# A change to a kernel

A Trainium2 kernel in raw Bass. Each change is traced through the code before it is run; then its result is given, and at the end why.

## The inputs

From the reference program:

~~~python
D_MODEL = 1024
BATCH = 1
SEQ = 512
DEPTH = 1
DEC_BATCH = 8
DEC_SEQ = 8
PAST_LEN = 256
PAGE_SIZE = 128
N_HEADS = 8
N_KV = 2
GROUP = N_HEADS // N_KV
HEAD_DIM = 64
ATTN_W = N_HEADS * HEAD_DIM
KV_W = N_KV * HEAD_DIM
CMP_LEN = 32
CMP_STRIDE = 16
SEL_LEN = 64
N_SEL = 8
WINDOW = 512
Q_BLOCK = 128
FORCE_BONUS = 1000.0
CONV_CH = D_MODEL // 2
CONV_WIDTH = 31
D_FF = 2816
FFN_CONV_WIDTH = 3
IN_W = ATTN_W + 6 * KV_W + 3 * N_HEADS + 2 * CONV_CH + 2 * D_MODEL
EPS = 1e-6
NEG = -1e30
TINY = 1e-30
kernel_name = "nsa_conformer_gated_hybrid_step"
~~~

The reference program's inputs, by name, type and shape:

~~~text
x_prompt: float32 [1, 512, 1024]
x_sample: float32 [8, 8, 1024]
cache_kv: float32 [1, 20, 128, 4, 2, 64]
state_kv_win: float32 [1, 8, 256, 2, 2, 64]
state_conv: float32 [1, 8, 30, 512]
state_ffn: float32 [1, 8, 2, 5632]
page_table: int32 [8, 2]
norm_mix_pre: float32 [1, 1024]
norm_mix_post: float32 [1, 1024]
norm_ffn_pre: float32 [1, 1024]
norm_ffn_post: float32 [1, 1024]
w_in: float32 [1, 1024, 4376]
w_phi_k: float32 [1, 2048, 64]
b_phi_k: float32 [1, 64]
w_phi_v: float32 [1, 2048, 64]
b_phi_v: float32 [1, 64]
w_attn_out: float32 [1, 512, 1024]
conv_w: float32 [1, 31, 512]
conv_b: float32 [1, 512]
conv_ln_g: float32 [1, 512]
conv_ln_b: float32 [1, 512]
w_conv_out: float32 [1, 512, 1024]
w_out: float32 [1, 1024, 1024]
w_up: float32 [1, 1024, 5632]
ffn_conv_w: float32 [1, 3, 5632]
ffn_conv_b: float32 [1, 5632]
w_down: float32 [1, 2816, 1024]
~~~

## The kernel

This version passes the check below. Parts that the changes do not touch are left out, as marked.

~~~python
from contextlib import ExitStack
import concourse.bass as bass
from concourse import mybir
F32 = mybir.dt.float32
F32R = mybir.dt.float32r
BF16 = mybir.dt.bfloat16
I32 = mybir.dt.int32
ALU = mybir.AluOpType
ACT = mybir.ActivationFunctionType
AX = mybir.AxisListType
P = 128
D = 1024
KT = D // P
SEQ = 512
DB, DT = 8, 8
NS = DB * DT
NT = SEQ + NS
TT = 5
HALF = NT // 2
PAST = 256
PAGE = 128
NPG = DB * PAST // PAGE
HEADS, KVH, G, HD = 8, 2, 4, 64
CL, CS = 32, 16
NCP = (SEQ - CL) // CS + 1
NCS = (PAST + DT - CL) // CS + 1
CC_T = SEQ + DB * PAST
NCALL = (CC_T - CL) // CS + 1
CH = 512
CT = CH // P
CW = 31
HIST = CW - 1
SB_S = HIST + DT
EXT = HIST + SEQ + DB * SB_S
FF = 2816
FT = FF // P
# ... lines 37 to 39 left out
EPS = 1e-6
# ... lines 41 to 47 left out
ROWS = [P] * 4 + [NS]
# ... lines 49 to 52 left out
P_GPRE = P_CB + CT
P_GFFN = P_GPRE + KT
P_LNG = P_GFFN + KT
P_LNB = P_LNG + CT
P_ALL = P_LNB + CT
# ... lines 58 to 63 left out
S_MRG = S_G0 + KT
S_OUT = S_MRG + KT
S_UP = S_OUT + KT
S_DOWN = S_UP + 2 * FT
S_END = S_DOWN + FT
KV_SLOT = (2, 3, 0, 4, 1, 5)
# ... lines 70 to 77 left out
AHEAD = 1
# ... lines 79 to 84 left out
def raw_value(s):
    return 16 * sum(slot_dmas(x) for x in range(s % 2, s + 1, 2))
UNITS = [(4 + hf, 0, g, c) for hf in range(2) for c in (0, 1, 2) for g in range(KVH)]
# ... lines 88 to 105 left out
def width(n):
    q, _, _, c = UNITS[n]
    return (q + 1) * P if q < 4 else (DB * NCS if c == 0 else PAST + NS)
def build_layer(nc, x_prompt, x_sample, cache_kv, state_kv_win, state_conv, state_ffn, page_table,
# ... lines 110 to 115 left out
    with ctx:
        base = (nc.sbuf_base + 63) // 32 * 32
        def at(name, shape, dt, col):
            return nc.alloc_sbuf_tensor_at(name, shape, dt, offset=base + 4 * col)
        A = 0
        B = A + 2 * KT * NT
        C = B + 6 * 1024
        DD = C + 4 * NT
        E = DD + 6 * NT
        FV = E + TT * 768
        GK = FV + NPG * P
        H = GK + 2 * DB * PAST
        I = H + NPG * P
        J = I + 4096 + 2 * CC_T + 2 * 768
        K = J + CT * EXT + CT * NT + 8
        zh = at("zh", [P, KT, NT], F32R, A)
        zl = at("zl", [P, KT, NT], F32R, A + KT * NT)
        sq_x = at("sq_x", [P, TT, D], F32, A)
        raw = at("raw", [P, 2, 1024], F32, B)
        wh = at("wh", [P, 2, 1024], F32R, B + 2048)
        wl = at("wl", [P, 2, 1024], F32R, B + 4096)
# ... lines 137 to 154 left out
        probs = at("probs", [P, 3, 512], F32, I + 4608)
        cprod = at("cprod", [P, 3, NT], F32, I + 4608)
        probs3 = at("probs3", [P, 512], F32, J + 2880)
        probs_at = [probs[:, 0, :], probs[:, 1, :], probs[:, 2, :], probs3[:, :]]
        pT = at("pT", [P, 3, 512], F32, I + 6144)
        pcT = at("pcT", [NCP, 2, HEADS, P], F32, I + 7680)
        sc = at("sc", [P, HEADS, NCP], F32, I + 9728)
        se = at("se", [P, HEADS, NCP], F32, I + 9728 + 256)
        sm = at("sm", [P, HEADS, NCP], F32, I + 9728 + 512)
        ext = at("ext", [P, CT, EXT], F32, J)
# ... lines 165 to 182 stand in the diff
        u = at("u", [P, 2, UEXT], F32, C + 2 * FT * NT)
        U2 = C + 2 * FT * NT + (2 * UEXT + 7) // 8 * 8
        cv = at("cv", [P, 2, CEXT], F32, U2)
        hs = at("hs", [P, NT], F32, U2 + 2 * CEXT)
        ulast = at("ulast", [P, 2 * FT, 18], F32, U2 + 2 * CEXT + NT)
        assert U2 + 2 * CEXT + NT + 2 * FT * 18 <= K - TT * D
        fb = at("fb", [P, TT, D], F32, A)
        ustage = at("ustage", [18, 2 * FF], F32, A + 2 * KT * NT - 2 * FF)
        junk2 = at("junk2", [P, 4, D], F32, A + TT * D)
        gpost2 = at("gpost2", [P, D], F32, C + 2 * FT * NT)
        junk3 = at("junk3", [P, D], F32, C + 2 * FT * NT + D)
        used = [K]
        def small(name, shape, dt=F32):
            cols = 1
            for d in shape[1:]:
                cols *= d
            if dt == BF16:
                cols = (cols + 1) // 2
# ... lines 201 to 203 left out
        ident = small("ident", [P, P])
# ... lines 205 to 214 left out
        par = small("par", [P, P_ALL])
        bphi = small("bphi", [P, 2])
        ss = small("ss", [P, TT])
        ssh = small("ssh", [P, 2, TT])
        rstd = small("rstd", [P, TT])
# ... lines 220 to 235 left out
        sfT = small("sfT", [P, 2 * FT, 2 * DB])
        pT_at = [pT[:, 0, :], pT[:, 1, :], pT[:, 2, :], pT3[:, :]]
        assert base + 4 * used[0] <= nc.sbuf_usable_end, (base + 4 * used[0], nc.sbuf_usable_end)
        ps = ctx.enter_context(nc.psum_tensor("ps", [P, 8, 512], F32))
        pf = ps[:, :, :].rearrange("p b n -> p (b n)")
        LO = 512 - HALF
        def pair(q, a=0, b=NT, m=P):
            return pf[0:m, 1024 * q + LO + a:1024 * q + LO + b]
        def sem(name):
            return ctx.enter_context(nc.semaphore(name))
        raw_in = [sem("raw_in0"), sem("raw_in1")]
        hi_done = sem("hi_done")
        lo_done = sem("lo_done")
        slot_used = sem("slot_used")
# ... lines 250 to 333 left out
        c_step = sem("c_step")
        m_attn = sem("m_attn")
        m_sig = sem("m_sig")
        m_mul = sem("m_mul")
        m_sum = sem("m_sum")
        m_hi = sem("m_hi")
        m_ok = sem("m_ok")
# ... lines 341 to 352 stand in the diff
        sq3 = sem("sq3")
        rs3_step = sem("rs3_step")
        rs3 = sem("rs3")
        xn2 = sem("xn2")
        z2_full = sem("z2_full")
        z2_hi = sem("z2_hi")
        z2_ok = sem("z2_ok")
# ... lines 360 to 386 left out
        xs_v = x_sample.rearrange("b t d -> (b t) d")
# ... lines 388 to 392 left out
        winp_v = win_prompt[0, 0].rearrange("t a g h -> t (a g h)")
        wins_v = win_sample[0].rearrange("b t a g h -> b t (a g h)")
        rawk = raw[:, :, :].rearrange("p s (k n) -> p s k n", n=P)
        whk = wh[:, :, :].rearrange("p s (k n) -> p s k n", n=P)
        wlk = wl[:, :, :].rearrange("p s (k n) -> p s k n", n=P)
# ... lines 398 to 403 stand in the diff
                return w, ext[:, c, l:l + SEQ], yc[:, c, 0:SEQ]
            return (w, ext[:, c, HIST + SEQ:EXT].rearrange("p (b t) -> p b t", t=SB_S)[:, :, l:l + DT],
                    yc[:, c, SEQ:NT].rearrange("p (b t) -> p b t", t=DT))
        block = ctx.enter_context(nc.Block())
        @block.sync
        def _(sp):
            for i in range(4):
                sp.dma_start(x[:, i, :], x_prompt[0, i * P:(i + 1) * P, :]).then_inc(x_in[i], 16)
            sp.dma_start(x[0:NS, 4, :], xs_v).then_inc(x_in[4], 16)
            def ring_free(s):
                sp.wait_ge(hi_done, s - 1)
                sp.wait_ge(lo_done, s - 1)
            def col_tile(s, v, c0, n=P):
# ... lines 417 to 419 left out
                sp.dma_start(dst, v[:, :, c0:c0 + n]).then_inc(raw_in[s % 2], 16)
# ... lines 421 to 425 left out
            for r in range(G):
                s = S_Q + r
                ring_free(s)
                for g in range(KVH):
                    c0 = (g * G + r) * HD
                    sp.dma_start(rawk[:, s % 2, :, g * HD:(g + 1) * HD], w_in_v[:, :, c0:c0 + HD])\
                      .then_inc(raw_in[s % 2], 16)
            col_tile(S_GATE, w_in_v, OFF_GATE, 24)
            for m in range(KT):
                col_tile(S_G1 + m, w_in_v, OFF_MRG + D + m * P)
            for m in range(KT):
                col_tile(S_G0 + m, w_in_v, OFF_MRG + m * P)
            for m in range(KT):
                s = S_MRG + m
                ring_free(s)
                for g in range(KVH):
# ... lines 442 to 450 stand in the diff
            with sp.Fori(0, FT) as i:
                for j in range(2):
                    b = (S_UP + j) % 2
                    c1 = sp.snap((i + 1) * P + j * FF)
                    split = sp.snap(2 * i + (S_UP + j - 1))
                    sp.wait_ge(lo_done, split)
                    sp.dma_start(rawk[:, b], w_up_v[:, :, bass.ds(c1 - P, P)]).then_inc(raw_in[b], 16)
            for half in range(2):
                for kc in range(FT // 2):
                    s = S_DOWN + half * (FT // 2) + kc
                    ring_free(s)
                    sp.dma_start(rawc[:, s % 2], w_down_v[:, 2 * kc:2 * kc + 2, half * 512:(half + 1) * 512])\
                      .then_inc(raw_in[s % 2], 16)
            for i in range(TT):
                sp.wait_ge(y_ok, i + 1)
                dst = y_prompt[0, i * P:(i + 1) * P, :] if i < 4 else ys_v
                sp.dma_start(dst, x1[0:ROWS[i], i, :]).then_inc(y_out, 16)
            sp.wait_ge(y_out, 16 * TT)
        @block.gpsimd
        def _(pool):
            pool.sem_inc(h_mul, AHEAD)
# ... lines 472 to 544 left out
            for l in range(1, CW):
# ... lines 546 to 548 left out
                nc.gpsimd.tensor_tensor(yc[:, CT - 1, :], yc[:, CT - 1, :], cprod[:, l % 3, :], ALU.add)\
                    .then_inc(conv_3, 1)
            pool.wait_ge(gsel_ok, 1)
            for n, (q, r, g, c) in enumerate(UNITS):
                pool.wait_ge(rinv_ok, n + 1)
                gate = gtok[:, q, c * HEADS + g * G + r:c * HEADS + g * G + r + 1] if q < 4 \
# ... lines 555 to 574 stand in the diff
                pool.wait_ge(act_ok, i + 1)
                nc.gpsimd.tensor_tensor(hs[:, 0:SEQ], cv[:, 0, 0:SEQ], cv[:, 1, 0:SEQ], ALU.mult)\
                    .then_inc(h_mul, 1)
                nc.gpsimd.tensor_tensor(
                    hs[:, SEQ:NT].rearrange("p (b t) -> p b t", t=DT),
                    cv[:, 0, SEQ:CEXT].rearrange("p (b t) -> p b t", t=DT + 2)[:, :, 2:DT + 2],
                    cv[:, 1, SEQ:CEXT].rearrange("p (b t) -> p b t", t=DT + 2)[:, :, 2:DT + 2],
                    ALU.mult).then_inc(h_mul, 1)
            pool.wait_ge(h_ok, FT + AHEAD)
            pool.dma_start(gpost2[:, :], g_ffn_post[0].partition_broadcast(P)).then_inc(gp2_in, 16)
# ... lines 585 to 592 left out
        def _(act):
            for counted in (u_ev[0], u_ev[1]):
                act.sem_inc(counted, AHEAD)
# ... lines 596 to 604 left out
            def hi(s):
                act.wait_ge(raw_in[s % 2], raw_value(s))
                if s >= 2:
                    act.wait_ge(slot_used, s - 1)
                n = KT * 24 if s == S_GATE else 1024
                nc.scalar.copy(wh[:, s % 2, 0:n], raw[:, s % 2, 0:n]).then_inc(hi_done, 1)
            for t in range(TT + 1):
                if t < TT:
                    m = ROWS[t]
                    act.wait_ge(x_in[t], 16)
                    nc.scalar.activation(sq_x[0:m, t, :], x[0:m, t, :], ACT.Square,
                                         accum_out=ss[0:m, t:t + 1]).then_inc(sq_done, 1)
# ... lines 617 to 627 left out
            for k in range(KT):
                act.wait_ge(z_full, k + 1)
                nc.scalar.activation(zh[:, k, :], pf[:, 1024 * (k % 4):1024 * (k % 4) + NT], ACT.Copy,
                                     scale=par[:, P_GPRE + k:P_GPRE + k + 1]).then_inc(zhi_ok, 1)
# ... lines 632 to 746 left out
            for n in range(NU + 7):
# ... lines 748 to 754 left out
                if 0 <= m < NU and m % 2:
                    q, _, _, c = UNITS[m]
# ... lines 757 to 785 left out
                for h in range(2):
                    c = n - LN_SQ[h]
                    if 0 <= c < CT:
                        act.wait_ge(ln_xc, CT * h + c + 1)
                        cols = slice(h * HALF, (h + 1) * HALF)
# ... lines 791 to 794 left out
                if n == LN_SWISH:
                    for c in range(CT):
                        act.wait_ge(ln_xn, c + 1)
                        nc.scalar.activation(lnsq[:, c, :], yc[:, c, :], ACT.Silu,
                                             bias=par[:, P_LNB + c:P_LNB + c + 1],
                                             scale=par[:, P_LNG + c:P_LNG + c + 1]).then_inc(silu_ok, 1)
# ... lines 801 to 813 left out
                    act.wait_ge(m_sum, m - 1)
                nc.scalar.activation(ms[:, m % 2, 0, :], g0_at[m], ACT.Sigmoid).then_inc(m_sig, 1)
            act.wait_ge(kv_out, 16 * (4 * 2 + 1 + DB))
            gate_0(0)
            gate_0(1)
            for m in range(KT):
# ... lines 820 to 827 stand in the diff
                else:
                    act.wait_ge(slot_used, s_end)
# ... lines 830 to 865 stand in the diff
                    b = (S_UP + j) % 2
                    act.wait_ge(raw_in[b], 16 * i + raw_value(S_UP + j + 2))
                    act.wait_ge(slot_used, 2 * i + (S_UP + j + 1))
                    nc.scalar.copy(wh[:, b, :], raw[:, b, :]).then_inc(hi_done, 1)
                    act.wait_ge(cv_step, 6 * i + AHEAD)
                    nc.scalar.copy(u[:, j, 2:2 + SEQ], pair(j, 0, SEQ)).then_inc(u_ev[j], 1)
                    nc.scalar.copy(u[:, j, 2 + SEQ:UEXT].rearrange("p (b t) -> p b t", t=DT + 2)[:, :, 2:DT + 2],
                                   pair(j, SEQ, NT).rearrange("p (b t) -> p b t", t=DT)).then_inc(u_ev[j], 1)
                act.wait_ge(cv_step, 6 * i + 3 + AHEAD)
                nc.scalar.activation(cv[:, 0, :], cv[:, 0, :], ACT.Gelu_apprx_tanh).then_inc(act_ok, 1)
            for kc in range(FT // 2):
                hi(S_DOWN + kc + 2)
                for q in range(2 * kc, min(2 * kc + 2, 11)):
                    act.wait_ge(ul_t, q + 1)
                    nc.scalar.copy(ustage[:, q * 512:(q + 1) * 512], ps[0:18, 5 + q % 3, :]).then_inc(ul_ev, 1)
# ... lines 881 to 898 left out
        def _(dve):
            def lo(s):
                dve.wait_ge(hi_done, s + 1)
                n = KT * 24 if s == S_GATE else 1024
                nc.vector.tensor_tensor(wl[:, s % 2, 0:n], raw[:, s % 2, 0:n], wh[:, s % 2, 0:n].bitcast(F32),
                                        ALU.subtract).then_inc(lo_done, 1)
# ... lines 905 to 1033 left out
            for n in range(NU + 7):
# ... lines 1035 to 1042 left out
                if 0 <= m < NU and m % 2 == 0:
                    q, _, _, c = UNITS[m]
# ... lines 1045 to 1071 left out
                for h in range(2):
                    cols = slice(h * HALF, (h + 1) * HALF)
# ... lines 1074 to 1083 left out
                if 0 <= c < CT:
                    dve.wait_ge(ln_step, 2)
                    cols = slice(c * NT // CT, (c + 1) * NT // CT)
                    nc.vector.reciprocal(lnv[:, cols], lnv[:, cols]).then_inc(ln_step, 1)
                for c in range(CT):
                    if n == LN_NORM + c:
# ... lines 1090 to 1092 left out
                        nc.vector.tensor_tensor(yc[:, c, :], yc[:, c, :], lnv[:, :], ALU.mult).then_inc(ln_xn, 1)
                for q in (3, 2, 1, 0, 4, 5):
                    if n == LAST[q] + 6:
                        dve.wait_ge(oh_ok, place(q) + 1)
                        if q < 4:
                            nc.vector.tensor_tensor(
                                ol[:, :, q * P:(q + 1) * P], ps[:, 6, :].rearrange("p (r t) -> p r t", r=G),
                                oh[:, :, q * P:(q + 1) * P].bitcast(F32), ALU.subtract).then_inc(ol_ok, 1)
                        else:
                            t0 = SEQ + (q - 4) * (NS // 2)
                            nc.vector.tensor_tensor(
                                ol[:, :, t0:t0 + NS // 2].rearrange("p r (b t) -> p b r t", t=DT),
                                ps[:, 6, 0:P].rearrange("p (b r t) -> p b r t", r=G, t=DT),
                                oh[:, :, t0:t0 + NS // 2].bitcast(F32).rearrange("p r (b t) -> p b r t", t=DT),
                                ALU.subtract).then_inc(ol_ok, 1)
            for c in range(CT):
# ... lines 1109 to 1115 stand in the diff
                dve.wait_ge(m_sig, m + 1)
                dve.wait_ge(m_attn, m + 1)
                nc.vector.tensor_tensor(ms[:, m % 2, 0, :], ms[:, m % 2, 0, :], pair(2 * (m % 2)), ALU.mult)\
                    .then_inc(m_mul, 1)
                dve.wait_ge(slot_used, S_MRG + m + 1)
                if m >= 2:
                    dve.wait_ge(m_sum, m - 1)
                nc.vector.tensor_tensor(ms[:, m % 2, 1, :], g1[:, m, :], pair(2 * (m % 2) + 1), ALU.mult)\
                    .then_inc(m_mul, 1)
                lo(S_MRG + m + 2)
                dve.wait_ge(m_sum, m + 1)
                nc.vector.tensor_copy(mh[:, m, :], msum[:, m % 2, :]).then_inc(m_hi, 1)
# ... lines 1128 to 1135 stand in the diff
                cols = slice(half * 512, (half + 1) * 512)
                nc.vector.tensor_tensor(out[0:m, i, cols], ps[0:m, (half * TT + i) % 8, :], gain[0:m, cols],
                                        ALU.mult).then_inc(done, 1)
            def first_half(sq, pre):
                dve.wait_ge(sq, TT)
                nc.vector.tensor_scalar(ssh[:, 0, 0:4], ssh[:, 0, 0:4], 1.0 / D, EPS, ALU.mult, ALU.add)\
                    .then_inc(pre, 1)
                nc.vector.tensor_scalar(ssh[0:NS, 0, 4:5], ssh[0:NS, 0, 4:5], 1.0 / D, EPS, ALU.mult, ALU.add)\
                    .then_inc(pre, 1)
            def mean_square(i, sq, pre, step):
                m = ROWS[i]
                dve.wait_ge(sq, TT + i + 1)
                dve.wait_ge(pre, 2)
                nc.vector.scalar_tensor_tensor(ss[0:m, i:i + 1], ssh[0:m, 1, i:i + 1], 1.0 / D, ssh[0:m, 0, i:i + 1],
                                               ALU.mult, ALU.add).then_inc(step, 1)
                dve.wait_ge(step, 2 * i + 1)
                nc.vector.reciprocal(ss[0:m, i:i + 1], ss[0:m, i:i + 1]).then_inc(step, 1)
            def add_normed(i, src, rs, ev, ok):
                m = ROWS[i]
                dve.wait_ge(rs, i + 1)
# ... lines 1156 to 1196 stand in the diff
                for j in range(2):
                    b = (S_UP + j) % 2
                    dve.wait_ge(hi_done, 2 * i + (S_UP + j + 3))
                    nc.vector.tensor_tensor(wl[:, b, :], raw[:, b, :], wh[:, b, :].bitcast(F32), ALU.subtract)\
                        .then_inc(lo_done, 1)
                    t = i + FT * j
                    hist = u[:, j, 2 + SEQ:UEXT].rearrange("p (b t) -> p b t", t=DT + 2)
                    dve.wait_ge(cv_step, 6 * i + 3 * j + AHEAD)
                    nc.vector.tensor_scalar(hist[:, :, 0:2],
                                            sfT[:, bass.ds(t, 1), :].rearrange("p o (b t) -> p (o b) t", t=2),
                                            1.0, None, ALU.mult).then_inc(u_hist, 1)
                    dve.wait_ge(u_ev[j], 2 * i + 2 + AHEAD)
                    nc.vector.tensor_scalar(ulast[:, bass.ds(t, 1), 0:2], u[:, j:j + 1, SEQ:SEQ + 2], 1.0, None,
                                            ALU.mult).then_inc(u_kept, 1)
                    nc.vector.tensor_scalar(
                        ulast[:, bass.ds(t, 1), 2:18].rearrange("p o (b t) -> p (o b) t", t=2),
                        hist[:, :, DT:DT + 2], 1.0, None, ALU.mult).then_inc(u_kept, 1)
                    if j == 0:
                        dve.wait_ge(h_mul, 2 * i + AHEAD)
# ... lines 1216 to 1238 left out
            for t in range(TT + 1):
# ... lines 1240 to 1242 left out
                if t >= 1:
                    add_normed(t - 1, fb, rs4, d_ev, y_ok)
        @block.tensor
        def _(pe):
            def three(out, a, b, start, stop):
                (ah, al), (bh, bl) = a, b
                nc.tensor.matmul(out, ah, bh, start=start, stop=False)
                nc.tensor.matmul(out, ah, bl, start=False, stop=False)
                return nc.tensor.matmul(out, al, bh, start=False, stop=stop)
            def tile(q, slot, k0, kn, src, m=P, view=None, halves=(0, 1)):
# ... lines 1253 to 1264 stand in the diff
            nc.tensor.transpose(ps[:, 6, 0:P], par_raw[:, 0, :], ident[:, :])
            nc.tensor.transpose(ps[:, 6, P:2 * P], par_raw[:, 1, :], ident[:, :])
            m = P_ALL - 2 * P
            nc.tensor.transpose(ps[:, 6, 2 * P:P_ALL], par_raw[0:m, 2, :], ident[0:m, 0:m]).then_inc(par_t, 1)
            def turn_x(src, full, taken):
                for k in range(KT):
                    if k == 3:
                        pe.wait_ge(par_ok, 2)
                    if k >= 4:
                        pe.wait_ge(taken, k - 3)
                    for i in range(TT):
                        c0 = 1024 * (k % 4) + i * P
                        mm = nc.tensor.transpose(pf[:, c0:c0 + ROWS[i]], src[0:ROWS[i], i, k * P:(k + 1) * P],
                                                 ident[0:ROWS[i], 0:ROWS[i]])
                    mm.then_inc(full, 1)
                pe.wait_ge(taken, KT)
# ... lines 1281 to 1283 left out
            for hf in range(2):
                for c in range(CT):
                    mm = nc.tensor.transpose(ps[:, 4 + hf, c * 120:(c + 1) * 120],
                                             scv[0:120, hf, c * P:(c + 1) * P], ident[0:120, 0:120])
                mm.then_inc(scv_t, 1)
            def past(n):
# ... lines 1290 to 1295 left out
                for j, c0 in enumerate((0, 128, 256, 512)):
                    mm = nc.tensor.transpose(ps[:, 4 + n % 4, j * P:(j + 1) * P], page[:, n % 2, c0:c0 + P],
                                             ident[:, :])
                mm.then_inc(past_t, 1)
            def compress(j, t0=0, t1=CL):
# ... lines 1301 to 1306 left out
                for t in range(t0, t1):
                    mm = nc.tensor.matmul(ps[:, 4, 0:NCALL], phi[:, t, :],
# ... lines 1309 to 1312 left out
            def state_rows():
                for c in range(CT):
                    mm = nc.tensor.transpose(ps[0:HIST, 5, c * P:(c + 1) * P], ext[:, c, SEQ:SEQ + HIST], ident[:, :])
                mm.then_inc(cst_t, 1)
                for q, (b0, nb) in enumerate(SEQ_GROUPS):
                    if q == 2:
                        pe.wait_ge(cmp_ok, 2)
                    for c in range(CT):
                        c0 = HIST + SEQ + b0 * SB_S
                        mm = nc.tensor.transpose(ps[0:nb * SB_S, (6, 7, 4)[q], c * P:(c + 1) * P],
                                                 ext[:, c, c0:c0 + nb * SB_S], ident[:, :])
                    mm.then_inc(cst_t, 1)
            def kv_rows(i):
# ... lines 1326 to 1332 left out
                for j in range(6):
                    c0 = (6 if i < 4 else 4) * 512 + j * P
                    mm = nc.tensor.transpose(pf[0:ROWS[i], c0:c0 + P], kvT[:, KV_SLOT[j], i * P:i * P + ROWS[i]], ident[:, :])
# ... lines 1336 to 1483 left out
            def values(p):
# ... lines 1485 to 1491 left out
                if q < 4:
# ... lines 1493 to 1498 left out
                    for j in range(q + 1):
                        for rows, pt, v0 in heads:
                            mm = nc.tensor.matmul(ps[rows, 6, cols], ktok[:, j, v0:v0 + HD], pt[:, j * P:(j + 1) * P],
# ... lines 1502 to 1526 left out
            for n in range(NU + 6):
# ... lines 1528 to 1548 left out
                for h in range(2):
                    cols = slice(h * HALF, (h + 1) * HALF)
                    if n == LN_MEAN[h]:
# ... lines 1552 to 1559 left out
                        for c in range(CT):
                            mm = nc.tensor.matmul(ps[:, 7, 0:HALF], mean_w[:, :], yc[:, c, cols],
                                                  start=(c == 0), stop=(c == CT - 1))
                        mm.then_inc(ln_mean, 1)
                    if n == LN_VAR[h]:
# ... lines 1565 to 1570 left out
                        for c in range(CT):
                            mm = nc.tensor.matmul(ps[:, 7, 0:HALF], mean_w[:, :], lnsq[:, c, cols],
                                                  start=(c == 0), stop=(c == CT - 1))
                        mm.then_inc(ln_var, 1)
# ... lines 1575 to 1577 left out
            pe.wait_ge(ln_step, 2)
            def attn_out(m):
                s = S_MRG + m
                pe.wait_ge(lo_done, s + 1)
                if m >= 2:
                    pe.wait_ge(m_mul, 2 * m - 2)
# ... lines 1584 to 1590 stand in the diff
            pe.wait_ge(g0_ev, 2 * KT)
            pe.wait_ge(c_step, 2 * CT)
            conv_out(0)
            conv_out(1)
            for m in range(2, KT):
                attn_out(m)
                conv_out(m)
            def token_major(s0, kn, lhs, lhs_ok, bank4, taken, tile_done, after):
                for half in range(2):
                    for kc in range(kn // 2):
                        s = s0 + half * (kn // 2) + kc
                        pe.wait_ge(lo_done, s + 1)
                        pe.wait_ge(lhs_ok, 2 * kc + 2 + AHEAD)
                        for i in range(TT):
                            bk = half * TT + i
                            if half == 0 and kc == 0 and bk == 4:
                                pe.wait_ge(bank4[0], bank4[1])
                            if kc == 0 and bk >= 8:
                                pe.wait_ge(taken, bk - 8 + 1)
                            for kk in range(2):
                                k = 2 * kc + kk
                                mm = three(ps[0:ROWS[i], bk % 8, :],
                                           (lhs[0][:, k, i * P:i * P + ROWS[i]], lhs[1][:, k, i * P:i * P + ROWS[i]]),
                                           (whc[:, s % 2, kk, :], wlc[:, s % 2, kk, :]), k == 0, k == kn - 1)
                            if half == 1 and kc == kn // 2 - 1 and i < TT - 1:
                                mm.then_inc(tile_done, 1)
# ... lines 1617 to 1638 stand in the diff
                pe.wait_ge(u_kept, 4 * FT)
                for q in range(2 * kc, min(2 * kc + 2, 11)):
                    if q >= 3:
                        pe.wait_ge(ul_ev, q - 2)
                    for t in range(4):
                        mm = nc.tensor.transpose(ps[0:18, 5 + q % 3, t * P:(t + 1) * P], ulast[:, 4 * q + t, :],
                                                 ident[:, :])
                    mm.then_inc(ul_t, 1)
            pe.wait_ge(u_ev[0], 2 * FT + AHEAD)
            pe.wait_ge(u_ev[1], 2 * FT + AHEAD)
# ... lines 1649 to 1672 left out
~~~

## The check

Each version is built for the chip and then run in the instruction-level simulator with its race detector on. The run must end, and the outputs must be finite and agree with the reference within bounds. A version can fail by a data race, a semaphore race, a deadlock, NaN or inf, wrong values, a read of memory that it has not written, or a refusal by the build. The simulator fills memory that was never written with NaN and refuses most reads of bytes that still belong to an earlier tile.

## Change 1, to the kernel above

~~~diff
--- before.py
+++ after.py
@@ -165,18 +165,25 @@
         yc = at("yc", [P, CT, NT], F32, J + CT * EXT + 8)
         lnsq = at("lnsq", [P, CT, NT], F32, J)
         lnv = at("lnv", [P, NT], F32, J + CT * NT)
-        ch = at("ch", [P, CT, NT], F32R, J + CT * EXT + 8)
-        cl = at("cl", [P, CT, NT], F32R, J)
+        ch = at("ch", [P, CT, NT], F32R, GK + 2880)
+        cl_at = [at(f"cl{c}", [P, NT], F32R, col)[:, :] for c, col in enumerate(
+            (GK + 2880 + CT * NT, DD, DD + NT, J - 1536))]
         g0_at = [at(f"g0_{t}", [P, NT], F32, col)[:, :] for t, col in enumerate(
-            (GK, GK + 2048, FV, FV + NT, FV + 2 * NT, GK + NT, GK + 2 * NT, GK + 2048 + NT))]
+            (GK, GK + 4 * NT, FV, FV + NT, FV + 2 * NT, GK + NT, GK + 2 * NT, GK + 3 * NT))]
         mh = at("mh", [P, KT, NT], F32R, I + KT * NT)
         ml = at("ml", [P, KT, NT], F32R, I)
         ms = at("ms", [P, 2, 2, NT], F32, E)
         msum = at("msum", [P, 2, NT], F32, E + 4 * NT)
         hb = at("hb", [P, TT, D], F32, FV)
         sf = at("sf", [2 * DB, 2 * FF], F32, C)
-        gpost = at("gpost", [P, D], F32, C + 2 * FF)
-        junk = at("junk", [P, TT, D], F32, A)
+        z2 = at("z2", [P, 2, 2, KT, HALF], F32R, A)
+        wo1 = at("wo1", [P, 2, 2, 1024], F32R, A)
+        wo2 = at("wo2", [P, 2, 2, 1024], F32R, A + 2 * KT * HALF)
+        wo3 = at("wo3", [P, 3, 1024], F32R, FV + TT * D)
+        wo4 = at("wo4", [P, 1024], F32R, E)
+        gpost = at("gpost", [P, D], F32, J - 1536)
+        gffn = at("gffn", [P, D], F32, J - 512)
+        assert FV + TT * D + 3 * 1024 <= I and J - 512 + D <= K - TT * D and C + 2 * FF <= E
         x1 = at("x1", [P, TT, D], F32, K - TT * D)
         hh = at("hh", [P, FT, NT], F32R, C)
         hl = at("hl", [P, FT, NT], F32R, C + FT * NT)
@@ -341,12 +348,12 @@
         x1_in = sem("x1_in")
         sf_in = sem("sf_in")
         gp_in = sem("gp_in")
+        gf_in = sem("gf_in")
         o_ev = sem("o_ev")
         sf_t = sem("sf_t")
         sf_ok = sem("sf_ok")
         o_tile = sem("o_tile")
         o_sq = sem("o_sq")
-        rs2_pre = sem("rs2_pre")
         rs2_step = sem("rs2_step")
         rs2 = sem("rs2")
         x1_ok = sem("x1_ok")
@@ -398,6 +405,25 @@
         rawc = raw[:, :, :].rearrange("p s (k n) -> p s k n", n=512)
         whc = wh[:, :, :].rearrange("p s (k n) -> p s k n", n=512)
         wlc = wl[:, :, :].rearrange("p s (k n) -> p s k n", n=512)
+        def out_w(st):
+            if st < 2:
+                b = (S_OUT + st) % 2
+                return wh[:, b, :], wl[:, b, :]
+            if st < 4:
+                return wo1[:, st - 2, 0, :], wo1[:, st - 2, 1, :]
+            if st < 6:
+                return wo2[:, st - 4, 0, :], wo2[:, st - 4, 1, :]
+            return wo3[:, st - 6, :], wo3[:, 2, :] if st == 6 else wo4[:, :]
+        def out_ps(i):
+            q = 1024 * (i if i < 4 else 2)
+            return pf[0:ROWS[i], q:q + D]
+        def z2_ps(i):
+            q = 1024 * (0, 1, 3, 1, 3)[i]
+            return pf[:, q:q + KT * ROWS[i]].rearrange("p (k t) -> p k t", t=ROWS[i])
+        def z2_piece(n):
+            i, a, b, h, c0 = ((0, 0, P, 0, 0), (1, 0, P, 0, P), (2, 0, 32, 0, 2 * P), (2, 32, P, 1, 0),
+                              (3, 0, P, 1, 96), (4, 0, NS, 1, 96 + P))[n]
+            return i, z2_ps(i)[:, :, a:b], z2[:, h, 0, :, c0:c0 + b - a], z2[:, h, 1, :, c0:c0 + b - a]
         def tap(c, l, part):
             w = par[:, P_CW + l * CT + c:P_CW + l * CT + c + 1]
             if part == 0:
@@ -442,9 +468,9 @@
                     sp.dma_start(rawk[g * HD:(g + 1) * HD, s % 2, 0:G], w_ao_v[g, :, :, m * P:(m + 1) * P])\
                       .then_inc(raw_in[s % 2], 16)
                 sp.dma_start(rawk[:, s % 2, G:KT], w_co_v[:, :, m * P:(m + 1) * P]).then_inc(raw_in[s % 2], 16)
-            for half in range(2):
-                for kc in range(KT // 2):
-                    s = S_OUT + half * (KT // 2) + kc
+            for kc in range(KT // 2):
+                for half in range(2):
+                    s = S_OUT + 2 * kc + half
                     ring_free(s)
                     sp.dma_start(rawc[:, s % 2], w_out_v[:, 2 * kc:2 * kc + 2, half * 512:(half + 1) * 512])\
                       .then_inc(raw_in[s % 2], 16)
@@ -555,20 +581,22 @@
                     else gsel[:, q - 4, c * KVH + g:c * KVH + g + 1]
                 w = probs_at[n % 4][:, 0:width(n)]
                 nc.gpsimd.tensor_scalar(w, w, rinv[:, n:n + 1], gate, ALU.mult, ALU.mult).then_inc(scaled, 1)
+            pool.wait_ge(c_step, 2 * CT)
+            pool.wait_ge(m_attn, 1)
+            for i in range(TT):
+                src = x_prompt[0, i * P:(i + 1) * P, :] if i < 4 else xs_v
+                pool.dma_start(x1[0:ROWS[i], i, :], src).then_inc(x1_in, 16)
+            pool.dma_start(gffn[:, :], g_ffn_pre[0].partition_broadcast(P)).then_inc(gf_in, 16)
             for m in range(KT):
                 pool.wait_ge(m_mul, 2 * m + 2)
                 if m >= 2:
                     pool.wait_ge(m_ok, m - 1 + AHEAD)
                 nc.gpsimd.tensor_tensor(msum[:, m % 2, :], ms[:, m % 2, 0, :], ms[:, m % 2, 1, :], ALU.add)\
                     .then_inc(m_sum, 1)
-            pool.wait_ge(m_ok, KT + AHEAD)
-            for i in range(TT):
-                src = x_prompt[0, i * P:(i + 1) * P, :] if i < 4 else xs_v
-                pool.dma_start(x1[0:ROWS[i], i, :], src).then_inc(x1_in, 16)
             pool.wait_ge(slot_used, S_OUT)
+            pool.dma_start(gpost[:, :], g_mix_post[0].partition_broadcast(P)).then_inc(gp_in, 16)
             pool.wait_ge(kv_out, 16 * (4 * 2 + 1 + DB))
             pool.dma_start(sf[:, :], state_ffn[0].rearrange("b t f -> (b t) f")).then_inc(sf_in, 16)
-            pool.dma_start(gpost[:, :], g_mix_post[0].partition_broadcast(P)).then_inc(gp_in, 16)
             with pool.Fori(0, FT) as i:
                 pool.wait_ge(h_ok, i + AHEAD)
                 pool.wait_ge(cv_step, 6 * i + 6 + AHEAD)
@@ -820,8 +848,11 @@
                 hi(S_MRG + m + 2)
                 if m + 2 < KT:
                     gate_0(m + 2)
-            for kc in range(KT // 2):
-                hi(S_OUT + kc + 2)
+            for st in range(2, 8):
+                s = S_OUT + st
+                act.wait_ge(raw_in[s % 2], raw_value(s))
+                act.wait_ge(slot_used, S_MRG)
+                nc.scalar.copy(out_w(st)[0], raw[:, s % 2, :]).then_inc(hi_done, 1)
             def square(i, half, s_end, junk_i, done):
                 if half == 1 and i < TT - 1:
                     act.wait_ge(o_tile if s_end == S_UP else d_tile, i + 1)
@@ -830,36 +861,55 @@
                 m = ROWS[i]
                 nc.scalar.activation(junk_i[0:m], ps[0:m, (half * TT + i) % 8, :], ACT.Square,
                                      accum_out=ssh[0:m, half, i:i + 1]).then_inc(done, 1)
-            for i in range(TT):
-                square(i, 0, S_OUT + KT // 2, junk[:, i, 0:512], o_sq)
-            for kc in range(KT // 2, KT - 1):
-                hi(S_OUT + kc + 2)
-            for t in range(TT + 3):
-                if t < TT:
-                    square(t, 1, S_UP, junk[:, t, 512:1024], o_sq)
-                if 1 <= t <= TT:
-                    i, m = t - 1, ROWS[t - 1]
-                    act.wait_ge(rs2_step, 2 * i + 2)
-                    nc.scalar.activation(rstd[0:m, i:i + 1], ss[0:m, i:i + 1], ACT.Sqrt).then_inc(rs2, 1)
-                if 2 <= t <= TT + 1:
-                    i, m = t - 2, ROWS[t - 2]
-                    act.wait_ge(x1_ok, i + 1)
-                    act.wait_ge(o_sq, TT + i + 1)
-                    nc.scalar.activation(junk[0:m, i, :], x1[0:m, i, :], ACT.Square,
-                                         accum_out=ss[0:m, i:i + 1]).then_inc(sq3, 1)
+            def square_out(i):
+                act.wait_ge(o_tile, i + 1)
+                m = ROWS[i]
+                nc.scalar.activation(hb[0:m, i, :], out_ps(i), ACT.Square, accum_out=ss[0:m, i:i + 1]).then_inc(o_sq, 1)
+            def root_out(i):
+                act.wait_ge(rs2_step, 2 * i + 2)
+                m = ROWS[i]
+                nc.scalar.activation(rstd[0:m, i:i + 1], ss[0:m, i:i + 1], ACT.Sqrt).then_inc(rs2, 1)
+            def square_x1(i):
+                act.wait_ge(x1_ok, i + 1)
+                m = ROWS[i]
+                nc.scalar.activation(hb[0:m, i, :], x1[0:m, i, :], ACT.Square,
+                                     accum_out=ss[0:m, i:i + 1]).then_inc(sq3, 1)
+            def root_x1(i):
+                act.wait_ge(rs3_step, 2 * i + 2)
+                m = ROWS[i]
+                nc.scalar.activation(rstd[0:m, i:i + 1], ss[0:m, i:i + 1], ACT.Sqrt).then_inc(rs3, 1)
+            def z2_high(n):
+                i, src, high, _ = z2_piece(n)
+                act.wait_ge(z2_full, i + 1)
+                if n < 3:
+                    act.wait_ge(slot_used, S_OUT + 4)
+                else:
+                    act.wait_ge(o_tile, TT)
+                nc.scalar.copy(high, src).then_inc(z2_hi, 1)
+            for t in range(6):
+                if t < 3:
+                    square_out(t)
+                if 1 <= t < 4:
+                    root_out(t - 1)
+                if 2 <= t < 5:
+                    square_x1(t - 2)
                 if t >= 3:
-                    i, m = t - 3, ROWS[t - 3]
-                    act.wait_ge(rs3_step, 2 * i + 2)
-                    nc.scalar.activation(rstd[0:m, i:i + 1], ss[0:m, i:i + 1], ACT.Sqrt).then_inc(rs3, 1)
-                    if i % 2 == 0:
-                        act.wait_ge(rs3, i + 1)
-                        nc.scalar.activation(hb[0:m, i, :], x1[0:m, i, :], ACT.Copy, scale=rstd[0:m, i:i + 1])\
-                            .then_inc(xn2, 1)
-            for k in range(KT):
-                act.wait_ge(z2_full, k + 1)
-                nc.scalar.activation(zh[:, k, :], pf[:, 1024 * (k % 4):1024 * (k % 4) + NT], ACT.Copy,
-                                     scale=par[:, P_GFFN + k:P_GFFN + k + 1]).then_inc(z2_hi, 1)
+                    root_x1(t - 3)
+            square_out(3)
+            root_out(3)
+            square_x1(3)
+            root_x1(3)
+            for n in range(3):
+                z2_high(n)
+            hi(S_UP)
             hi(S_UP + 1)
+            square_out(4)
+            z2_high(3)
+            root_out(4)
+            z2_high(4)
+            square_x1(4)
+            root_x1(4)
+            z2_high(5)
             act.wait_ge(u_pad, 1)
             with act.Fori(0, FT) as i:
                 for j in range(2):
@@ -1109,7 +1159,7 @@
                 dve.wait_ge(silu_ok, c + 1)
                 nc.vector.tensor_copy(ch[:, c, :], lnsq[:, c, :]).then_inc(c_step, 1)
                 dve.wait_ge(c_step, 2 * c + 1)
-                nc.vector.tensor_tensor(cl[:, c, :], lnsq[:, c, :], ch[:, c, :].bitcast(F32), ALU.subtract)\
+                nc.vector.tensor_tensor(cl_at[c], lnsq[:, c, :], ch[:, c, :].bitcast(F32), ALU.subtract)\
                     .then_inc(c_step, 1)
             dve.wait_ge(kv_out, 16 * (4 * 2 + 1 + DB))
             for m in range(KT):
@@ -1128,8 +1178,11 @@
                 dve.wait_ge(m_hi, m + 1)
                 nc.vector.tensor_tensor(ml[:, m, :], msum[:, m % 2, :], mh[:, m, :].bitcast(F32), ALU.subtract)\
                     .then_inc(m_ok, 1)
-            for kc in range(KT // 2):
-                lo(S_OUT + kc + 2)
+            for st in range(2, 8):
+                s = S_OUT + st
+                dve.wait_ge(hi_done, s + 1)
+                high, low = out_w(st)
+                nc.vector.tensor_tensor(low, raw[:, s % 2, :], high.bitcast(F32), ALU.subtract).then_inc(lo_done, 1)
             def gained(i, half, sq, out, gain, done):
                 dve.wait_ge(sq, half * TT + i + 1)
                 m = ROWS[i]
@@ -1156,41 +1209,66 @@
                 dve.wait_ge(ev, TT + i + 1)
                 nc.vector.scalar_tensor_tensor(x1[0:m, i, :], src[0:m, i, :], rstd[0:m, i:i + 1], x1[0:m, i, :],
                                                ALU.mult, ALU.add).then_inc(ok, 1)
+            def scaled_out(i):
+                dve.wait_ge(o_sq, i + 1)
+                m = ROWS[i]
+                nc.vector.tensor_scalar(ss[0:m, i:i + 1], ss[0:m, i:i + 1], 1.0 / D, EPS, ALU.mult, ALU.add)\
+                    .then_inc(rs2_step, 1)
+                dve.wait_ge(rs2_step, 2 * i + 1)
+                nc.vector.reciprocal(ss[0:m, i:i + 1], ss[0:m, i:i + 1]).then_inc(rs2_step, 1)
+                nc.vector.tensor_tensor(hb[0:m, i, :], out_ps(i), gpost[0:m, :], ALU.mult).then_inc(o_ev, 1)
+            def add_out(i):
+                dve.wait_ge(rs2, i + 1)
+                dve.wait_ge(o_ev, i + 1)
+                m = ROWS[i]
+                nc.vector.scalar_tensor_tensor(x1[0:m, i, :], hb[0:m, i, :], rstd[0:m, i:i + 1], x1[0:m, i, :],
+                                               ALU.mult, ALU.add).then_inc(x1_ok, 1)
+            def mean_x1(i):
+                dve.wait_ge(sq3, i + 1)
+                m = ROWS[i]
+                nc.vector.tensor_scalar(ss[0:m, i:i + 1], ss[0:m, i:i + 1], 1.0 / D, EPS, ALU.mult, ALU.add)\
+                    .then_inc(rs3_step, 1)
+                dve.wait_ge(rs3_step, 2 * i + 1)
+                nc.vector.reciprocal(ss[0:m, i:i + 1], ss[0:m, i:i + 1]).then_inc(rs3_step, 1)
+            def norm_x1(i):
+                dve.wait_ge(rs3, i + 1)
+                m = ROWS[i]
+                nc.vector.scalar_tensor_tensor(hb[0:m, i, :], x1[0:m, i, :], rstd[0:m, i:i + 1], gffn[0:m, :],
+                                               ALU.mult, ALU.mult).then_inc(xn2, 1)
+            def z2_low(n):
+                _, src, high, low = z2_piece(n)
+                dve.wait_ge(z2_hi, n + 1)
+                nc.vector.tensor_tensor(low, src, high.bitcast(F32), ALU.subtract).then_inc(z2_ok, 1)
             dve.wait_ge(gp_in, 16)
-            for i in range(TT):
-                gained(i, 0, o_sq, hb, gpost, o_ev)
-            first_half(o_sq, rs2_pre)
+            dve.wait_ge(gf_in, 16)
             dve.wait_ge(x1_in, 16 * TT)
-            for kc in range(KT // 2, KT - 1):
-                lo(S_OUT + kc + 2)
-            for t in range(TT + 3):
-                if t < TT:
-                    gained(t, 1, o_sq, hb, gpost, o_ev)
-                    mean_square(t, o_sq, rs2_pre, rs2_step)
-                if 1 <= t <= TT:
-                    add_normed(t - 1, hb, rs2, o_ev, x1_ok)
-                if t == TT + 1:
-                    dve.wait_ge(sf_t, 1)
-                    nc.vector.tensor_copy(sfT[:, :, :].rearrange("p t r -> p (t r)"), pf[:, 1024:1024 + 2 * FT * 16])\
-                        .then_inc(sf_ok, 1)
-                if 2 <= t <= TT + 1:
-                    i, m = t - 2, ROWS[t - 2]
-                    dve.wait_ge(sq3, i + 1)
-                    nc.vector.tensor_scalar(ss[0:m, i:i + 1], ss[0:m, i:i + 1], 1.0 / D, EPS, ALU.mult, ALU.add)\
-                        .then_inc(rs3_step, 1)
-                    dve.wait_ge(rs3_step, 2 * i + 1)
-                    nc.vector.reciprocal(ss[0:m, i:i + 1], ss[0:m, i:i + 1]).then_inc(rs3_step, 1)
-                if t >= 3 and t % 2 == 0:
-                    i, m = t - 3, ROWS[t - 3]
-                    dve.wait_ge(rs3, i + 1)
-                    nc.vector.tensor_scalar(hb[0:m, i, :], x1[0:m, i, :], rstd[0:m, i:i + 1], None, ALU.mult)\
-                        .then_inc(xn2, 1)
-            for k in range(KT):
-                dve.wait_ge(z2_hi, k + 1)
-                nc.vector.scalar_tensor_tensor(zl[:, k, :], pf[:, 1024 * (k % 4):1024 * (k % 4) + NT],
-                                               par[:, P_GFFN + k:P_GFFN + k + 1], zh[:, k, :].bitcast(F32),
-                                               ALU.mult, ALU.subtract).then_inc(z2_ok, 1)
+            for t in range(6):
+                if t < 3:
+                    scaled_out(t)
+                if 1 <= t < 4:
+                    add_out(t - 1)
+                if 2 <= t < 5:
+                    mean_x1(t - 2)
+                if t >= 3:
+                    norm_x1(t - 3)
+            scaled_out(3)
+            dve.wait_ge(sf_t, 1)
+            nc.vector.tensor_copy(sfT[:, :, :].rearrange("p t r -> p (t r)"), pf[:, 1024:1024 + 2 * FT * 16])\
+                .then_inc(sf_ok, 1)
+            add_out(3)
+            mean_x1(3)
+            norm_x1(3)
+            for n in range(3):
+                z2_low(n)
+            lo(S_UP)
             lo(S_UP + 1)
+            scaled_out(4)
+            z2_low(3)
+            add_out(4)
+            z2_low(4)
+            mean_x1(4)
+            norm_x1(4)
+            z2_low(5)
             dve.wait_ge(sf_ok, 1)
             nc.vector.memset(u[:, :, 0:2], 0.0).then_inc(u_pad, 1)
             with dve.Fori(0, FT) as i:
@@ -1253,12 +1331,15 @@
                 for h in halves:
                     cols = slice(h * HALF, (h + 1) * HALF)
                     for k in range(kn):
+                        if src is z2:
+                            a = (src[:, h, 0, k, :], src[:, h, 1, k, :])
+                        else:
+                            a = (src[0][:, k, cols], src[1][k][:, cols] if src[0] is ch else src[1][:, k, cols])
                         if view is None:
                             w = (whk[:, slot, k0 + k, :], wlk[:, slot, k0 + k, :])
                         else:
                             w = (view[0][:, k, :], view[1][:, k, :])
-                        last = three(pair(q, h * HALF, (h + 1) * HALF, m), w,
-                                     (src[0][:, k, cols], src[1][:, k, cols]), k == 0, k == kn - 1)
+                        last = three(pair(q, h * HALF, (h + 1) * HALF, m), w, a, k == 0, k == kn - 1)
                 return last
             pe.wait_ge(const_ok, 1)
             pe.wait_ge(par_in, 16 * 9)
@@ -1584,7 +1665,7 @@
                 tile(2 * (m % 2), s % 2, 0, CT, (oh, ol)).then_inc(m_attn, 1)
             def conv_out(m):
                 s = S_MRG + m
-                tile(2 * (m % 2) + 1, s % 2, CT, CT, (ch, cl)).then_inc(slot_used, 1)
+                tile(2 * (m % 2) + 1, s % 2, CT, CT, (ch, cl_at)).then_inc(slot_used, 1)
             pe.wait_ge(ol_ok, 6)
             attn_out(0)
             attn_out(1)
@@ -1617,22 +1698,71 @@
                         mm.then_inc(slot_used, 1)
                         after(half, kc)
             pe.wait_ge(m_mul, 2 * KT - 2)
-            token_major(S_OUT, KT, (mh, ml), m_ok, (m_mul, 2 * KT), o_ev, o_tile, lambda half, kc: None)
+            def out_mm(i, kc, half, used=False):
+                w = [v.rearrange("p (k n) -> p k n", n=512) for v in out_w(2 * kc + half)]
+                for kk in range(2):
+                    k = 2 * kc + kk
+                    mm = three(out_ps(i)[:, half * 512:(half + 1) * 512],
+                               (mh[:, k, i * P:i * P + ROWS[i]], ml[:, k, i * P:i * P + ROWS[i]]),
+                               (w[0][:, kk, :], w[1][:, kk, :]), k == 0, k == KT - 1)
+                    if used:
+                        mm.then_inc(slot_used, 1)
+                return mm
+            def turn_z2(i):
+                pe.wait_ge(xn2, i + 1)
+                for k in range(KT):
+                    mm = nc.tensor.transpose(z2_ps(i)[:, k, :], hb[0:ROWS[i], i, k * P:(k + 1) * P],
+                                             ident[0:ROWS[i], 0:ROWS[i]])
+                mm.then_inc(z2_full, 1)
+            for kc in range(KT // 2):
+                pe.wait_ge(m_ok, 2 * kc + 2 + AHEAD)
+                for half in range(2):
+                    pe.wait_ge(lo_done, S_OUT + 2 * kc + half + 1)
+                    for i in range(3):
+                        if kc == 0 and i == 2:
+                            pe.wait_ge(m_mul, 2 * KT)
+                        mm = out_mm(i, kc, half)
+                        if kc == KT // 2 - 1 and half == 1:
+                            mm.then_inc(o_tile, 1)
+            for kc in range(KT // 2):
+                for half in range(2):
+                    mm = out_mm(3, kc, half)
+            mm.then_inc(o_tile, 1)
             pe.wait_ge(sf_in, 16)
+            pe.wait_ge(o_ev, 2)
             for t in range(2 * FT):
                 mm = nc.tensor.transpose(pf[:, 1024 + 16 * t:1024 + 16 * (t + 1)], sf[:, t * P:(t + 1) * P],
                                          ident[0:16, 0:16])
             mm.then_inc(sf_t, 1)
-            pe.wait_ge(sf_ok, 1)
-            pe.wait_ge(o_ev, 2 * TT)
-            pe.wait_ge(o_sq, 2 * TT)
-            pe.wait_ge(xn2, TT)
-            turn_x(hb, z2_full, z2_ok)
-            with pe.Fori(0, FT) as i:
+            turn_z2(0)
+            pe.wait_ge(o_ev, 3)
+            for kc in range(KT // 2):
+                for half in range(2):
+                    mm = out_mm(4, kc, half, kc in (1, 2))
+                if kc == 0:
+                    pe.wait_ge(sf_ok, 1)
+                    turn_z2(1)
+                if kc == 1:
+                    pe.wait_ge(o_ev, 4)
+                    turn_z2(2)
+            mm.then_inc(o_tile, 1)
+            pe.wait_ge(z2_ok, 2)
+            turn_z2(3)
+            pe.wait_ge(lo_done, S_UP + 1)
+            pe.wait_ge(z2_ok, 3)
+            tile(0, S_UP % 2, 0, KT, z2, halves=(0,))
+            pe.wait_ge(lo_done, S_UP + 2)
+            pe.wait_ge(z2_ok, 5)
+            tile(1, (S_UP + 1) % 2, 0, KT, z2, halves=(0,))
+            turn_z2(4)
+            pe.wait_ge(z2_ok, 6)
+            tile(0, S_UP % 2, 0, KT, z2, halves=(1,)).then_inc(slot_used, 1)
+            tile(1, (S_UP + 1) % 2, 0, KT, z2, halves=(1,)).then_inc(slot_used, 1)
+            with pe.Fori(1, FT) as i:
                 for j in range(2):
                     pe.wait_ge(lo_done, 2 * i + (S_UP + j + 1))
                     pe.wait_ge(u_ev[j], 2 * i + AHEAD)
-                    tile(j, (S_UP + j) % 2, 0, KT, z).then_inc(slot_used, 1)
+                    tile(j, (S_UP + j) % 2, 0, KT, z2).then_inc(slot_used, 1)
             def last_rows(half, kc):
                 if half or kc > 5:
                     return
~~~

### Trace

1. Hunks, in order.
 - Layout: `ch`, `cl_at`, `g0_at`, `gpost` move. `z2`, `wo1` to `wo4` and `gffn` are new, and `junk` goes.
 - Semaphores: `gf_in` is added, `rs2_pre` removed.
 - Helpers: `out_w`, `out_ps`, `z2_ps`, `z2_piece`.
 - SP: `w_out` is loaded kc-outer, half-inner.
 - Pool: the `x1` and `gffn` loads come before the `m_sum` loop, and `gpost` follows `slot_used`.
 - ACT: all eight output weights are split early, then per-tile squares, roots and `z2_high`.
 - DVE: matching lows, then `scaled_out`, `add_out`, `mean_x1`, `norm_x1`, `z2_low`.
 - PE: `tile` accepts `z2`; `out_mm`, `turn_z2`; the first up tile is peeled and the loop is `Fori(1, FT)`.

2. Columns. NT=576, HALF=288, EXT=846. A=0, B=9216, C=15360, DD=17664, E=21120, FV=24960, GK=27008, H=31104, I=33152, J=43904, K=49600.
 - `ch` 29888..32192; `cl_at` 32192..32768, 17664..18240, 18240..18816, 42368..42944.
 - `g0_at` fills 27008..29888 and 24960..26688, so it misses `ch`.
 - `ml` 33152..37760, `mh` 37760..42368, `ms` 21120..23424, `hb` 24960..30080.
 - `wo1` 0..4096, `wo2` 4608..8704, `wo3` 30080..33152, `wo4` 21120..22144.
 - `gpost` 42368..43392, `gffn` 43392..44416, `x1` 44480..49600, `sf` 15360..20992.
 - All three terms of the assert hold.
 The owners of GK, H and DD during attention are in omitted lines. The new `ch` and `cl` writes come after the DVE loop that computes `ol` for all six groups behind `oh_ok`, hence after the attention products. The exact moment of the `g0` writes is not printed.

3. Does the early `x1` load trample the conv data? It covers part of `lnsq` and all of `yc`. Pool waits `c_step` 2*CT=8: every copy and subtract from `lnsq` has finished, and through `silu_ok` the `yc` reads have too. `m_attn` 1 follows `ol_ok` 6, which retires `probs3`. `gffn` covers old `sm` columns and the front of `lnsq`; the same waits cover it. Pool blocking here is harmless, because `attn_out(0)` needs no `m_sum`.

4. `gpost` overlaps `cl_at[3]` and `sf` overlaps `cl_at[1]` and `cl_at[2]`. Both follow `pool.wait_ge(slot_used, S_OUT)`, which is reached only when the last `conv_out` is done.

5. Output weights. SP writes s=S_OUT+2kc+half and `out_w(2 * kc + half)` selects the same stage. The conditional in the last return binds to the second tuple element: st 6 gives `wo3[:, 0]`, `wo3[:, 2]`, and st 7 gives `wo3[:, 1]`, `wo4`.
 ACT tests only `slot_used` S_MRG. Is `wo3` then written under live `ch`? ACT's preceding `hi(S_OUT + 1)` already waited `slot_used` S_OUT, so all conv reads are over. `wo4` lies on `ms`; DVE passed `m_sum` 8 before its stage loop, so Pool has read `ms`. `wo1` and `wo2` replace `z`, whose readers precede S_MRG. The `hi_done` and `lo_done` counts stay at one per stage.

6. Output PSUM. Tiles 0 to 3 use banks 0-1, 2-3, 4-5, 6-7, and each half is a whole bank with its own start flag, so no group clears another. `m_mul` 14 frees banks 0-3 and `m_mul` 16 frees 4-7 before i=2. Tile 4 reuses banks 4-5 after `o_ev` 3. The `sf` transposes cover 704 columns in banks 2-3 after `o_ev` 2. `o_tile` rises 1, 2, 3 on the last half of kc=3, then 4 and 5.

7. `slot_used`. Tile 4 increments once per kk for kc 1 and 2: 2*2*2=8, from S_OUT to S_UP. At S_OUT+4 all kc 0 and 1 products are complete, because the Trainium skill's TensorE page says MATMULs complete in program order. So `z2` half 0 may overwrite `wo1`. Half 1 waits `o_tile` 5, which retires `wo2`. `hi(S_UP)` overwrites `wh` of stage 0 after S_UP-1, when kc=0 is long done.

8. Statistics, tile 0. Square gives `o_sq` 1; DVE raises `rs2_step` to 1 and 2; root gives `rs2` 1; `add_out` gives `x1_ok` 1; the next square, `sq3` 1, `rs3_step` 2, `rs3` 1 and `xn2` 1 follow. Each reuse of `ss`, `rstd` and `hb` goes through one of these. Tile 4 ends at `rs2_step` 10 and `rs3_step` 10. `hb[4]` shares 29888..30080 with dead `ch`. The gain is now `gffn` along the row, so no `par` scaling is needed.

9. Does the interleaving lock? PE reaches `turn_z2(0)` with `xn2` 1, produced in DVE's t=3 without any later PE result. DVE's wait on `sf_t` is met before that turn. `turn_z2(1)` needs `sf_ok`; `turn_z2(2)` needs `o_ev` 4 and `xn2` 3, both available. ACT then does pieces 0-2 and `hi(S_UP)`; SP supplied that raw after `lo_done` S_UP-1. PE finishes tile 4. Piece 3 needs only tile 2's turn. `turn_z2(3)` needs `z2_ok` 2 and `xn2` 4, and it feeds piece 4. `norm_x1(4)` runs after `z2_low(4)` and before `turn_z2(4)`; piece 5 closes. No cycle.

10. Turn banks: 0-1, 2-3, 6-7, 2-3, 6. `turn_z2(1)` waits `sf_ok`, `turn_z2(3)` waits `z2_ok` 2, and `turn_z2(4)` follows `z2_ok` 5. The up tile writes bank 0 after `z2_ok` 3, bank 2 after 5, banks 1 and 3 after 6. Pieces fill half 0 as 128+128+32 and half 1 as 96+128+64, both 288.

11. Pieces 2 and 3 both read banks 6-7. Can ACT's `z2_high(3)` meet DVE's `z2_low(2)`? No printed wait orders them, and the Trainium skill's PSUM page counts read against read as a collision. Between them ACT runs `hi(S_UP)`, `hi(S_UP + 1)` and `square_out(4)`, each about 1024 elements, while `z2_low(2)` is 256 elements released by `z2_hi` 3. DVE could be late only if held up by its own earlier work, and it has just to follow pieces 0 and 1. Overlap looks improbable, and two reads alter no data in a happens-before sense. This stays a residual risk.

12. Peeled loop. Trip 0 signals S_UP+1 and S_UP+2, just what ACT's i=0 waits ask. PE's i=1 waits `u_ev` 3 and `lo_done` S_UP+3, which follow. The last trip i=21 keeps the old arithmetic. `u` lies on `mh`, and `cv`, `hs`, `ulast` lie on `gpost` and `gffn`; `z2_low(5)` follows `o_tile` 5 and tile 4's whole normalisation, so these are dead. `hl[0]` on `hb[3]` comes after its turn in PE order.

13. Operands. `z2_low`, `scaled_out` and the lows take at most one PSUM input, the matmul operands are F32R written by ACT or DVE, and each matmul stays inside one bank. `src is z2` and `src[0] is ch` select the intended views; `cl_at[k]` is sliced by column.

14. Forecast: no certain fault appears. The riskiest new access is `z2` overwriting `wo1`, closed by `act.wait_ge(slot_used, S_OUT + 4)`. Remaining doubt rests on the unordered reads of step 11 and on the unprinted GK and DD users; a pass is expected.

Verdict before the run: it passes the check (chance of passing: 77 in 100).

### Result

The version failed with a data race.

~~~text
PsumBankConflict: PSUM bank conflict (core 0): Activation READ(ps) and the earlier DVE READ(ps) both use PSUM bank 6, partitions 0-31, and nothing orders them: the earlier instruction is DVE instruction #665 and engine Activation is only synchronized with DVE instructions through #661.
Prior Instruction I-3605 : DVE TensorTensor wait:S[z2_hi]>=3 out=[dt.float32r@z2_104_set+2560:[[9216, 128], [288, 8], [1, 32]]] in=[dt.float32@ps_set+3072:[[4096, 128], [128, 8], [1, 32]], dt.float32@z2_104_set+256:[[9216, 128], [288, 8], [1, 32]]] op=AluOpType.subtract  update:S[z2_ok]++1
Current Instruction I-2076 : ACT TensorCopy wait:S[o_tile]>=5 out=[dt.float32r@z2_104_set+4608:[[9216, 128], [288, 8], [1, 96]]] in=[dt.float32@ps_set+3104:[[4096, 128], [128, 8], [1, 96]]]  update:S[z2_hi]++1
~~~

## Trying a fix

Step 11 found it: DVE #665, waiting `z2_hi` >= 3, is `z2_low(2)`; Activation, waiting `o_tile` >= 5, is `z2_high(3)`. Both read bank 6, and Activation is synchronized only through DVE #661. A repair needs `z2_ok` 3 before piece 3; no other printed piece pair lacks order.

~~~diff
--- before.py
+++ after.py
@@ -886,4 +886,6 @@
                 else:
                     act.wait_ge(o_tile, TT)
+                if n == 3:
+                    act.wait_ge(z2_ok, 3)
                 nc.scalar.copy(high, src).then_inc(z2_hi, 1)
             for t in range(6):
~~~

`z2_low(2)` raises `z2_ok` to 3, so `z2_high(3)` can no longer meet its read. No cycle arises: `z2_low(2)` needs only `z2_hi` 3, which ACT has already raised. `z2_ok` 4 follows `z2_hi` 4, hence the new wait. Pieces 4 and 5 are ordered through PE's `z2_ok` 2 and 5. The remaining risk is a later fault in the peeled loop or at left-out lines that this message hid. Chance of passing: 86 in 100.

The patched version passed the check.

The pass confirms that the wait removes the reported conflict and builds no deadlock; the patched version was not run on a chip. It cures the fault, giving up only the overlap of piece 3's ACT read with `z2_low(2)`, the very overlap at fault. A PE wait for `z2_ok` 3 before tile 4's `kc` 3 products would also order the pair, but would hold PE as well.

## Why change 1 failed

Accesses by two engines to one PSUM bank in the same 32-partition quadrant need an order, reads included: that is the check's rule here and the Trainium skill's PSUM page. Before the change, `turn_x` refilled a bank pair only after `pe.wait_ge(taken, k - 3)`, with `z2_ok` as `taken`, so ACT's next read of that pair followed DVE's last. On a chip the two reads could come back wrong if they overlapped; whether they would was not run.

The trace in hindsight. Step 11 named the exact pair, then let it go: "Overlap looks improbable, and two reads alter no data in a happens-before sense." It had just written "No printed wait orders them" and cited the skill page that counts read against read as a collision. The message says that "nothing orders them", so missing order alone decides. The roughly 1024-element ACT instructions between the two reads are a timing estimate and give no edge to DVE. Listing ACT's waits after `root_x1(3)` and up to `z2_high(3)` (`z2_full`, `slot_used`, `raw_in`, `o_tile`) and following each back to its producer shows none that requires `z2_low(2)`.

Step 9's "Piece 3 needs only tile 2's turn" leaves out `act.wait_ge(o_tile, TT)`, which also applies to it. Step 14 ranked the `wo1` overwrite first although `slot_used` closes it, and left the unordered reads as mere doubt. The patched version passed with one added wait on ACT.

To carry over. When two engines access one PSUM bank in the same quadrant, as ACT and DVE do here with the pieces of one tile, look for an order between each access and the other engine's earlier accesses there. One wait can give it, or a chain of waits through a third engine, as PE's `z2_ok` waits do for pieces 4 and 5. Different columns, read-only access or a long gap of work do not supply it.
